# A change to a kernel

A Trainium2 kernel in Tile for eight cores. Each change is traced through the code before it is run; then its result is given, and at the end why.

## The inputs

From the reference program:

~~~python
D_MODEL = 1024
BATCH = 1
SEQ = 512
DEPTH = 2
EXPAND = 2
D_INNER = EXPAND * D_MODEL
D_POOL = D_INNER // 2
D_SB = D_INNER - D_POOL
POOL_WINDOWS = (2, 4, 8, 16)
N_POOL_GROUPS = len(POOL_WINDOWS)
POOL_GROUP = D_POOL // N_POOL_GROUPS
SB_HEAD_DIM = 64
SB_HEADS = D_SB // SB_HEAD_DIM
SB_BLOCK = 128
CONV_WIDTH = 3
D_CONV = D_INNER
D_IN_EVEN = D_POOL + 3 * D_SB + D_INNER
D_IN_ODD = 3 * D_CONV + D_INNER
N_EVEN = (DEPTH + 1) // 2
N_ODD = DEPTH // 2
EPS = 1e-6
kernel_name = "hybrid_pool_stickbreak_shortconv_adaln"
_drawn_inputs = setup_float32
def setup_float32(seed: int = 0) -> dict:
    key = jax.random.key(0)
    ks = jax.random.split(key, 16)
    f32 = jnp.float32
    D = D_MODEL
    nrm = lambda k, shp, sc: jax.random.normal(k, shp, f32) * sc
    return {
        "x": nrm(ks[0], (BATCH, SEQ, D), 1.0),
        "c": nrm(ks[1], (BATCH, D), 1.0),
        "norm_g": 1.0 + nrm(ks[2], (DEPTH, D), 0.02),
        "ada_w": nrm(ks[3], (DEPTH, D, 3 * D), 0.1 * D ** -0.5),
        "ada_b": nrm(ks[4], (DEPTH, 3 * D), 0.01),
        "even_w_in": nrm(ks[5], (N_EVEN, D, D_IN_EVEN), D ** -0.5),
        "pool_w": nrm(ks[6], (N_EVEN, N_POOL_GROUPS, POOL_GROUP, POOL_GROUP), POOL_GROUP ** -0.5),
        "pool_scale": 1.0 + nrm(ks[7], (N_EVEN, D_POOL), 0.02),
        "even_w_out": nrm(ks[8], (N_EVEN, D_INNER, D), D_INNER ** -0.5),
        "odd_w_in": nrm(ks[9], (N_ODD, D, D_IN_ODD), D ** -0.5),
        "conv_w": nrm(ks[10], (N_ODD, CONV_WIDTH, D_CONV), CONV_WIDTH ** -0.5),
        "conv_b": nrm(ks[11], (N_ODD, D_CONV), 0.01),
        "odd_w_out": nrm(ks[12], (N_ODD, D_INNER, D), D_INNER ** -0.5),
        "final_g": 1.0 + nrm(ks[13], (D,), 0.02),
    }
def setup_float32(seed=0):
    import zlib
    import numpy as np
    out = dict(_drawn_inputs(seed))
    spreads = {}
    factors = {'ada_b': 2.971, 'pool_scale': 19.607, 'conv_b': 25.831, 'final_g': 7.533}
    for name, (base, spread) in spreads.items():
        noise = np.random.default_rng([zlib.crc32(name.encode()), seed]).standard_normal(out[name].shape)
        drawn = base * np.exp(spread * noise) if base else spread * noise
        out[name] = __import__('jax').numpy.asarray(drawn.astype(out[name].dtype))
    for name, factor in factors.items():
        out[name] = (out[name] * factor).astype(out[name].dtype)
    return out
def setup_inputs():
    return {k: jnp.asarray(v).astype(jnp.bfloat16) for k, v in setup_float32(0).items()}
~~~

## The kernel

This version passes the check below.

~~~python
import numpy as np
import ml_dtypes
import concourse.bass as bass
from concourse import mybir
from concourse.libnrt import get_dma_mask_from_physical
from concourse.replica_groups import PhysicalAddress, logical_to_physical_core_id
BF = mybir.dt.bfloat16
F32 = mybir.dt.float32
A = mybir.AluOpType
F = mybir.ActivationFunctionType
G = [list(range(8))]
PAIRS = [[(0, 1), (2, 3), (4, 5), (6, 7)], [(0, 4), (1, 5), (2, 6), (3, 7)]]
EPS = 1e-6
P = 128
C8 = ("core_a", "core_b", "hbm")
def input_shard_spec():
    return {
        "c": (None, C8),
        "ada_w": (None, C8, None),
        "pool_scale": (None, C8),
        "pool_w": (None, ("core_a", "core_b"), None, "hbm"),
        "conv_w": (None, None, C8),
        "conv_b": (None, C8),
        "odd_w_out": (None, C8, None),
    }
def const_tables():
    i = np.arange(P)
    ident = np.eye(P)
    tri = np.where(i[:, None] >= i[None, :], -1.0, 0.0)
    ones = -np.ones((P, P))
    mask = np.where(i[:, None] >= i[None, :], -30000.0, 0.0)
    mean = np.full((P, P), 1.0 / 1024)
    cb = np.concatenate([ident, tri, ones, mask, mean], axis=1).astype(ml_dtypes.bfloat16)
    blk = (i[:, None] % 32 == i[None, :] % 32).astype(np.float32)
    pools = []
    for w in (2, 4, 8, 16):
        t, s = i[:, None], i[None, :]
        band = (t <= s) & (t > s - w)
        d0 = np.where(band, 1.0 / np.minimum(s + 1, w), 0.0) - np.eye(P)
        d = np.where(band, 1.0 / w, 0.0) - np.eye(P)
        s16 = np.arange(16)[None, :]
        cor = np.where((t - P) > s16 - w, 1.0 / w, 0.0)
        pools.append(np.concatenate([d0, d, cor], axis=1))
    pt = np.stack(pools).astype(ml_dtypes.bfloat16)
    return cb, blk, pt
def kernel(tc, ins, outs):
    nc = tc.nc
    x = ins["x"]
    out = outs[0]
    cb_np, blk_np, pt_np = const_tables()
    cb_d = nc.inline_tensor(cb_np, name="cb_tab")
    blk_d = nc.inline_tensor(blk_np, name="blk_tab")
    pt_d = nc.inline_tensor(pt_np, name="pt_tab")
    with tc.sbuf_pool(name="sb", bufs=1) as sb, tc.psum_pool(name="ps", bufs=4) as pp:
        def ps(name, dt=F32, tag="w"):
            return pp.tile([P, 512 if dt == F32 else 1024], dt, name=name, tag=tag)
        ada_r = [sb.tile([P, 8, n], F32, name=f"ada_r{n}") for n in (16, 32)]
        pr = [[[sb.tile([P, 8, 64], BF, name=f"pr{l}{h}{b}") for b in range(4)] for h in range(2)] for l in range(2)]
        h1_r = [sb.tile([P, 8, 256], BF, name=f"h1_r{h}") for h in range(2)]
        fin_r = [sb.tile([P, 8, 256], BF, name=f"fin_r{h}") for h in range(2)]
        bufs = [*ada_r, *[t for l in pr for h in l for t in h], *h1_r, *fin_r]
        def after(ld, inst):
            if inst is not None:
                tc.add_manual_dep(ld.ins, inst.ins.name, mybir.DependencyInfo(mybir.DependencyClass.Sync, mybir.DependencyReason.DATA), reason="pace loads")
        def dma(dst, src, eng=None, gate=None):
            after((eng or nc.sync).dma_start(out=dst, in_=src), gate)
        def load(name, shape, src, eng=None, gate=None):
            t = sb.tile(shape, BF, name=name)
            dma(t[:], src, eng, gate)
            return t
        def load_x(i, eng=None, gate=None):
            return load(f"x{i}", [P, 1024], x[0, i * P:(i + 1) * P, :], eng, gate)
        nc.scalar.preload_act_table_set("exp_and_others")
        cc_ = load("ccol", [P, 1], ins["c"][:, :].rearrange("o p -> p o"), nc.scalar)
        cb = sb.tile([P, 5 * P], BF, name="cb")
        dma(cb[:, 0:P], cb_d[:, 0:P], nc.scalar)
        ident, tri, ones, maskm, mean = (cb[:, k * P:(k + 1) * P] for k in range(5))
        xt = [load_x(0)]
        adaw = sb.tile([P, 2, 3072], BF, name="adaw")
        dma(adaw[:, 0, 0:2048], ins["ada_w"][0, :, 0:2048])
        xt.append(load_x(1))
        vec = sb.tile([73, P], BF, name="vec")
        dma(vec[0:48, :], ins["ada_b"][:, :].rearrange("l (j p) -> (l j) p", p=P), nc.scalar)
        dma(vec[48:64, :], ins["norm_g"][:, :].rearrange("l (k p) -> (l k) p", p=P), nc.scalar)
        pid = nc.sync.partition_id()
        grp = pid // 2
        w0 = ins["even_w_in"][0].rearrange("(k p) n -> p k n", p=P)
        wq = load("wq", [P, 8, P], w0[:, :, bass.ds(pid * P + 1024, P)])
        dma(vec[64:65, :], ins["pool_scale"][:, :], nc.gpsimd)
        dma(vec[65:71, :], ins["conv_w"][0].rearrange("j (i p) -> (j i) p", p=P), nc.gpsimd)
        dma(cb[:, P:], cb_d[:, P:], nc.gpsimd)
        dma(vec[71:73, :], ins["conv_b"][:, :].rearrange("o (i p) -> (o i) p", p=P), nc.gpsimd)
        th = sb.tile([P, 1], F32, name="th")
        nc.scalar.activation(th[:], cc_[:], F.Tanh, scale=0.5)
        tc1 = sb.tile([P, 1], F32, name="tc1")
        nc.vector.tensor_scalar(out=tc1[:], in0=th[:], scalar1=0.5, scalar2=0.5, op0=A.mult, op1=A.add)
        sc = sb.tile([P, 1], BF, name="sc")
        nc.vector.tensor_tensor(out=sc[:], in0=tc1[:], in1=cc_[:], op=A.mult)
        mhalf = sb.tile([P, 1], F32, name="mhalf")
        nc.vector.memset(mhalf[:], -0.5)
        onesf = sb.tile([32, P], F32, name="onesf")
        nc.vector.memset(onesf[:], 1.0)
        warm = sb.tile([P, 512], BF, name="warm")
        nc.vector.memset(warm[:], 0.0)
        wps = ps("warm")
        for _ in range(9):
            nc.tensor.matmul(wps[:], lhsT=warm[:, 0:P], rhs=warm[:], start=True, stop=True)
        for t in fin_r:
            nc.vector.memset(t[:], 0.0)
        def rsqrt(name, ms, mul):
            n = ms.shape[1]
            p = ms.shape[0]
            t = sb.tile([p, n], F32, name=name + "_t")
            nc.vector.tensor_scalar(out=t[:], in0=ms, scalar1=mul, scalar2=EPS, op0=A.mult, op1=A.add)
            r = sb.tile([p, n], F32, name=name + "_r")
            nc.gpsimd.tensor_tensor(out=r[:], in0=t[:], in1=mhalf[0:p, :].to_broadcast([p, n]), op=A.pow)
            return r
        with tc.collective(replica_groups=G, shared_outs=[b[:] for b in bufs], sems=24) as cc0, tc.manual_schedule():
            st_ = {"i": 0}
            def send(dst, src, **kw):
                s = cc0.sems[st_["i"]]
                st_["i"] += 1
                cc0.remote_dma_broadcast_einops(dst[:], src, remote_sem=s, **kw)
                cc0.wait_inc(s, 16, acquire=[dst[:]])
            def gather(dst, src):
                send(dst, src, repeat="R p f -> S p R f")
            def a2a(dst, src):
                send(dst, src, rearrange="R p (S t) -> S p R t")
            def ada_part(name, cols, dst):
                pm = ps("pm" + name)
                n = len(cols)
                for j, (l, c) in enumerate(cols):
                    nc.tensor.matmul(pm[:, j:j + 1], lhsT=adaw[:, l, c * P:(c + 1) * P], rhs=sc[:, 0:1], start=(j == 0), stop=(j == n - 1))
                m = sb.tile([P, n], F32, name="m" + name)
                i = nc.vector.tensor_copy(m[:], pm[:, 0:n])
                gather(dst, m[:])
                return i
            def ada_sum(name, dst, bias):
                n = dst.shape[2]
                t = sb.tile([P, n], F32, name="as" + name)
                nc.vector.tensor_reduce(out=t[:], in_=dst[:].rearrange("p r j -> p j r"), axis=mybir.AxisListType.X, op=A.add)
                for o, b in bias:
                    w = b.shape[1]
                    nc.vector.tensor_tensor(out=t[:, o:o + w], in0=t[:, o:o + w], in1=b, op=A.add)
                return t
            def warm_pe(n):
                for _ in range(n):
                    nc.tensor.matmul(wps[:], lhsT=warm[:, 0:P], rhs=warm[:], start=True, stop=True)
            hT = [sb.tile([P, 8, 256], BF, name=f"hT{h}") for h in range(2)]
            xns = [sb.tile([P, 1024], BF, name=f"xn{i}") for i in range(4)]
            sss = [sb.tile([P, 1], F32, name=f"ss{i}") for i in range(4)]
            rss = {}
            def stats(i):
                nc.scalar.activation(xns[i][:], xt[i][:], F.Square, accum_out=sss[i][:])
            def rstd_x(i):
                rss[i] = rsqrt(f"r0{i}", sss[i][:], 1.0 / 1024)
            def norm_x(i):
                nc.vector.tensor_scalar(out=xns[i][:], in0=xt[i][:], scalar1=rss[i][:, 0:1], scalar2=None, op0=A.mult)
            def trans_x(i, xp):
                for k in range(8):
                    nc.tensor.transpose(xp[k % 2][:, (k // 2) * 256 + (i % 2) * P:(k // 2) * 256 + (i % 2 + 1) * P], xns[i][:, k * P:(k + 1) * P], ident)
            def modulate(h, xp):
                for k in range(8):
                    src = xp[k % 2][:, (k // 2) * 256:(k // 2 + 1) * 256]
                    if k % 2 == 0:
                        nc.vector.tensor_scalar(out=hT[h][:, k, :], in0=src, scalar1=a0[:, k:k + 1], scalar2=sh0[:, k:k + 1], op0=A.mult, op1=A.add)
                    else:
                        nc.scalar.activation(hT[h][:, k, :], src, F.Identity, scale=a0[:, k:k + 1], bias=sh0[:, k:k + 1])
            stats(0)
            stats(1)
            nc.scalar.preload_act_table_set("softplus")
            xp0 = [ps(f"xp0{b}", BF) for b in range(2)]
            rstd_x(0)
            norm_x(0)
            ada_sent = ada_part("0", [(0, c) for c in range(16)], ada_r[0])
            trans_x(0, xp0)
            rstd_x(1)
            vps = ps("vps", BF)
            nc.tensor.transpose(vps[:, 0:73], vec[:, :], ident[0:73, 0:73])
            vt = sb.tile([P, 73], F32, name="vt")
            nc.vector.tensor_copy(vt[:], vps[:, 0:73])
            ab, ng = vt[:, 0:48], vt[:, 48:64]
            psc, cw, cbias = vt[:, 64:65], vt[:, 65:71], vt[:, 71:73]
            nc.vector.tensor_scalar(out=vt[:, 64:73], in0=vt[:, 64:73], scalar1=0.5, scalar2=None, op0=A.mult)
            norm_x(1)
            warm_pe(2)
            trans_x(1, xp0)
            wk = load("wk", [P, 8, P], w0[:, :, bass.ds(pid * P + 2048, P)], gate=ada_sent)
            xt.append(load_x(2))
            xt.append(load_x(3))
            wu = load("wu", [P, 8, 256], w0[:, :, bass.ds(grp * 256, 256)])
            wg = load("wg", [P, 2, P], ins["pool_w"][0, 0].rearrange("(t p) n -> p t n", p=P))
            wvu = sb.tile([P, 8, 256], BF, name="wvu")
            dma(wvu[:, :, 0:P], w0[:, :, bass.ds(pid * P + 3072, P)])
            wgp = load("wgp", [P, 8, P], w0[:, :, bass.ds(pid * P + 4096, P)])
            wgs = load("wgs", [P, 8, P], w0[:, :, bass.ds(pid * P + 5120, P)])
            dma(adaw[:, 0, 2048:3072], ins["ada_w"][0, :, 2048:3072])
            dma(adaw[:, 1, :], ins["ada_w"][1])
            pt = load("pt", [P, 272], pt_d[bass.ds(grp, 1), :, :].rearrange("o p n -> (o p) n"))
            wo0 = sb.tile([P, 2, 1024], BF, name="wo0")
            for s in range(2):
                dma(wo0[:, s, :], ins["even_w_out"][0, bass.ds(pid * P + s * 1024, P), :])
            xo = load("xo", [32, 2, 1024], x[0].rearrange("(h s) d -> s h d", h=2)[bass.ds(pid * 32, 32)])
            as0 = ada_sum("0", ada_r[0], [(0, ab[:, 0:16])])
            sh0 = as0[:, 0:8]
            a0 = sb.tile([P, 8], F32, name="a0")
            nc.vector.scalar_tensor_tensor(out=a0[:], in0=as0[:, 8:16], scalar=1.0, in1=ng[:, 0:8], op0=A.add, op1=A.mult)
            modulate(0, xp0)
            kT = sb.tile([P, 512], BF, name="kT")
            vu = sb.tile([P, 4, 256], BF, name="vu")
            qT = [None, None]
            GRP = [[[(0, 0, 256), (1, 256, 128)]],
                   [[(0, 0, 256), (1, 256, 256)], [(2, 0, 256), (3, 256, 128)]]]
            def proj0(name, w, h):
                t = ps(name)
                for k in range(8):
                    nc.tensor.matmul(t[:, 0:256], lhsT=w[:, k, :], rhs=hT[h][:, k, :], start=(k == 0), stop=(k == 7))
                return t
            def qk(h):
                pq = proj0(f"pq{h}", wq, h)
                qT[h] = sb.tile([P, 256], BF, name=f"qT{h}")
                nc.vector.tensor_scalar(out=qT[h][:], in0=pq[:, 0:256], scalar1=0.125, scalar2=None, op0=A.mult)
                pk = proj0(f"pk{h}", wk, h)
                nc.vector.tensor_copy(kT[:, h * 256:(h + 1) * 256], pk[:, 0:256])
            zps = {}
            def scores(h):
                for gi, g in enumerate(GRP[h]):
                    W = g[-1][1] + g[-1][2]
                    t = sb.tile([P, 2, W], BF, name=f"sp{h}{gi}")
                    zs = [ps(f"z{h}{gi}{hd}", tag="z") for hd in range(2)]
                    for kt, c0, wd in g:
                        for hd in range(2):
                            hp = slice(hd * 64, hd * 64 + 64)
                            nc.tensor.matmul(zs[hd][:, c0:c0 + wd], lhsT=kT[hp, kt * P:(kt + 1) * P], rhs=qT[h][hp, 256 - wd:256], start=(kt == g[0][0]), stop=(kt == g[-1][0] and kt < 2 * h), tile_position=(hd * 64, 0))
                    for hd in range(2):
                        diag = [c0 for kt, c0, wd in g if kt >= 2 * h]
                        for c0 in diag:
                            nc.tensor.matmul(zs[hd][:, c0:c0 + P], lhsT=ident, rhs=maskm, start=False, stop=(c0 == diag[-1]))
                        nc.scalar.activation(t[:, hd, :], zs[hd][:, 0:W], F.Softplus)
                        zps[h, gi, hd] = zs[hd]
                    sp[h, gi] = t
            sp = {}
            def weights(h):
                flat = [(gi, t) for gi, g in enumerate(GRP[h]) for t in g]
                res = []
                for gi, g in enumerate(GRP[h]):
                    W = g[-1][1] + g[-1][2]
                    at = sb.tile([P, 2, W], BF, name=f"at{h}{gi}")
                    for hd in range(2):
                        af = zps[h, gi, hd]
                        mms = [(0, W, tri, sp[h, gi][:, hd, 0:W])]
                        for kt, c0, wd in g:
                            for gj, (k2, c2, w2) in flat:
                                if k2 > kt:
                                    mms.append((c0 + wd - w2, w2, ones, sp[h, gj][:, hd, c2:c2 + w2]))
                        for mi, (c0, wd, lt, rh) in enumerate(mms):
                            nc.tensor.matmul(af[:, c0:c0 + wd], lhsT=lt, rhs=rh, start=False, stop=(mi == len(mms) - 1), skip_group_check=True)
                        nc.scalar.activation(at[:, hd, :], af[:, 0:W], F.Exp)
                    res.append(at)
                return res
            def attend(h, at, g2):
                po = ps(f"po{h}")
                flat = [(gi, t) for gi, g in enumerate(GRP[h]) for t in g]
                for hd in range(2):
                    for fi, (gi, (kt, c0, wd)) in enumerate(flat):
                        nc.tensor.matmul(po[hd * 64:hd * 64 + 64, 256 - wd:256], lhsT=vu[:, kt, hd * 64:hd * 64 + 64], rhs=at[gi][:, hd, c0:c0 + wd], start=(fi == 0), stop=(fi == len(flat) - 1), tile_position=(0, hd * 64))
                y = sb.tile([P, 256], BF, name=f"ysb{h}")
                nc.vector.scalar_tensor_tensor(out=y[:], in0=po[:, 0:256], scalar=0.5, in1=g2[:], op0=A.mult, op1=A.mult)
                return y
            def values(h):
                for i in range(2):
                    pv = ps(f"pv{h}{i}")
                    for k in range(8):
                        nc.tensor.matmul(pv[:, 0:256], lhsT=hT[h][:, k, i * P:(i + 1) * P], rhs=wvu[:, k, :], start=(k == 0), stop=(k == 7))
                    nc.vector.tensor_copy(vu[:, 2 * h + i, :], pv[:, 0:256])
            def silu2(name, pg):
                t = sb.tile([P, 256], BF, name="th" + name, tag="tht", bufs=3)
                nc.scalar.activation(t[:], pg[:, 0:256], F.Tanh, scale=0.5)
                g = sb.tile([P, 256], BF, name="g2" + name, tag="g2", bufs=4)
                nc.vector.scalar_tensor_tensor(out=g[:], in0=t[:], scalar=1.0, in1=pg[:, 0:256], op0=A.add, op1=A.mult)
                return g
            def pool(h, g2):
                yp = ps(f"yp{h}")
                for i in range(2):
                    st = 2 * h + i
                    dm = pt[:, 0:P] if st == 0 else pt[:, P:2 * P]
                    nc.tensor.matmul(yp[:, i * P:(i + 1) * P], lhsT=vu[:, st, P:256], rhs=dm, start=(i == 0), stop=False)
                    if st > 0:
                        nc.tensor.matmul(yp[:, i * P:i * P + 16], lhsT=vu[:, st - 1, P:256], rhs=pt[:, 256:272], start=False, stop=(i == 1))
                y = sb.tile([P, 256], BF, name=f"ypool{h}")
                nc.vector.scalar_tensor_tensor(out=y[:], in0=yp[:, 0:256], scalar=psc, in1=g2[:], op0=A.mult, op1=A.mult)
                return y
            def partial_mm(l, wo, y, s, tiles):
                for b in range(4):
                    for d in range(2):
                        dt = PAIRS[l][b][d]
                        nc.tensor.matmul(tiles[b][:, d * 256:(d + 1) * 256], lhsT=wo[:, s, dt * P:(dt + 1) * P], rhs=y[:], start=(d == 0 and s == 0), stop=(d == 1 and s == 1))
                    if s == 1:
                        yield b
            def partial_send(l, h, b, t, gate):
                inst = None
                pb = sb.tile([P, 8, 2, 32], BF, name=f"pb{l}{h}{b}", tag=f"pb{b}", bufs=2)
                for d in range(2):
                    dt = PAIRS[l][b][d]
                    dst = pb[:, :, d, :]
                    src = t[:, d * 256:(d + 1) * 256].rearrange("p (s t) -> p s t", t=32)
                    if b % 2 == 0:
                        inst = nc.vector.tensor_scalar(out=dst, in0=src, scalar1=gate[:, dt:dt + 1], scalar2=None, op0=A.mult)
                    else:
                        inst = nc.scalar.activation(dst, src, F.Identity, scale=gate[:, dt:dt + 1])
                a2a(pr[l][h][b], pb[:].rearrange("p s d t -> p (s d t)"))
                return inst
            def partial_first(l, h, wo, y):
                tiles = [ps(f"op{l}{h}{b}", tag="z") for b in range(4)]
                for _ in partial_mm(l, wo, y, 0, tiles):
                    pass
                return tiles
            def partial_second(l, h, wo, y, tiles, gate):
                inst = None
                for b in partial_mm(l, wo, y, 1, tiles):
                    inst = partial_send(l, h, b, tiles[b], gate)
                return inst
            def out_partial(l, h, wo, ys, gate):
                inst = None
                for b in range(4):
                    t = ps(f"op{l}{h}{b}")
                    for d in range(2):
                        dt = PAIRS[l][b][d]
                        for s in range(2):
                            nc.tensor.matmul(t[:, d * 256:(d + 1) * 256], lhsT=wo[:, s, dt * P:(dt + 1) * P], rhs=ys[s][:], start=(d == 0 and s == 0), stop=(d == 1 and s == 1))
                    inst = partial_send(l, h, b, t, gate)
                return inst
            hi, lo = [None, None], [None, None]
            mids = {}
            def mid_sum(h):
                S = ps(f"S{h}")
                for dt in range(8):
                    nc.tensor.matmul(S[:, dt * 32:(dt + 1) * 32], lhsT=xo[:, h, dt * P:(dt + 1) * P], rhs=ident[0:32, 0:32], start=(dt == 0), stop=False)
                for b in range(4):
                    for r in range(8):
                        nc.tensor.matmul(S[:, b * 64:(b + 1) * 64], lhsT=ident, rhs=pr[0][h][b][:, r, :], start=False, stop=(b == 3 and r == 7))
                sq = sb.tile([P, 256], BF, name=f"sq{h}")
                nc.scalar.activation(sq[:], S[:, 0:256], F.Square)
                xa = sb.tile([P, 8, 32], BF, name=f"xa{h}")
                nc.vector.tensor_tensor(out=xa[:], in0=S[:, 0:256].rearrange("p (d t) -> p d t", t=32), in1=a1[:].unsqueeze(2).to_broadcast([P, 8, 32]), op=A.mult)
                hi[h] = sb.tile([P, 256], BF, name=f"hi{h}")
                nc.scalar.copy(hi[h][:], S[:, 0:256])
                mids[h] = S, sq, xa
            def mid_norm(h):
                S, sq, xa = mids[h]
                mp = ps(f"mp{h}")
                for dt in range(8):
                    nc.tensor.matmul(mp[0:32, 0:1], lhsT=sq[:, dt * 32:(dt + 1) * 32], rhs=mean[:, 0:1], start=(dt == 0), stop=(dt == 7))
                rt = rsqrt(f"r1{h}", mp[0:32, 0:1], 1.0)
                dg = sb.tile([32, 32], F32, name=f"dg{h}")
                nc.vector.tensor_scalar(out=dg[:], in0=ident[0:32, 0:32], scalar1=rt[:, 0:1], scalar2=None, op0=A.mult)
                mids[h] = S, xa, dg
            def mid_send(h):
                S, xa, dg = mids[h]
                rb = ps(f"rb{h}")
                nc.tensor.matmul(rb[:, 0:32], lhsT=onesf[:], rhs=dg[:], start=True, stop=True)
                r = rb[:, 0:32]
                hm = sb.tile([P, 8, 32], BF, name=f"hm{h}")
                nc.vector.tensor_tensor(out=hm[:], in0=xa[:], in1=r.unsqueeze(1).to_broadcast([P, 8, 32]), op=A.mult)
                nc.vector.tensor_tensor(out=hm[:], in0=hm[:], in1=sh1.unsqueeze(2).to_broadcast([P, 8, 32]), op=A.add)
                gather(h1_r[h], hm[:].rearrange("p a t -> p (a t)"))
                lo[h] = sb.tile([P, 256], BF, name=f"lo{h}")
                nc.vector.tensor_tensor(out=lo[h][:], in0=S[:, 0:256], in1=hi[h][:], op=A.subtract)
            cu = [sb.tile([P, 2 + 512], BF, name=f"cu{i}") for i in range(2)]
            for i in range(2):
                nc.vector.memset(cu[i][:, 0:2], 0.0)
            def proj1(name, w, i, h):
                t = ps(name)
                for k in range(8):
                    nc.tensor.matmul(t[:, 0:256], lhsT=w[:, k, i * P:(i + 1) * P], rhs=h1_r[h][:, :, k * 32:(k + 1) * 32], start=(k == 0), stop=(k == 7))
                return t
            def layer1(h, i, hooks=()):
                def run(k):
                    if k < len(hooks) and hooks[k]:
                        hooks[k]()
                n = f"{h}{i}"
                pc = proj1("pc" + n, wgc, i, h)
                gc = sb.tile([P, 256], BF, name="gc" + n, tag="gc", bufs=2)
                nc.scalar.copy(gc[:], pc[:, 0:256])
                run(0)
                pu_ = proj1("pu1" + n, w1u, i, h)
                o = 2 + h * 256
                nc.vector.tensor_tensor(out=cu[i][:, o:o + 256], in0=pu_[:, 0:256], in1=gc[:], op=A.mult)
                t0 = sb.tile([P, 256], BF, name="t0" + n, tag="t0", bufs=2)
                t1 = sb.tile([P, 256], F32, name="t1" + n, tag="t1", bufs=2)
                t2 = sb.tile([P, 256], BF, name="t2" + n, tag="t2", bufs=2)
                nc.vector.tensor_scalar(out=t0[:], in0=cu[i][:, o:o + 256], scalar1=cw[:, 4 + i:5 + i], scalar2=cbias[:, i:i + 1], op0=A.mult, op1=A.add)
                nc.vector.scalar_tensor_tensor(out=t1[:], in0=cu[i][:, o - 1:o + 255], scalar=cw[:, 2 + i:3 + i], in1=t0[:], op0=A.mult, op1=A.add)
                nc.vector.scalar_tensor_tensor(out=t2[:], in0=cu[i][:, o - 2:o + 254], scalar=cw[:, i:i + 1], in1=t1[:], op0=A.mult, op1=A.add)
                run(1)
                g = silu2("1" + n, proj1("pg1" + n, wgt, i, h))
                cs = sb.tile([P, 256], BF, name="cs" + n, tag="cs", bufs=2)
                nc.vector.tensor_tensor(out=cs[:], in0=t2[:], in1=g[:], op=A.mult)
                run(2)
                pb = proj1("pb1" + n, wgb, i, h)
                y = sb.tile([P, 256], BF, name="y1" + n)
                nc.vector.tensor_tensor(out=y[:], in0=pb[:, 0:256], in1=cs[:], op=A.mult)
                return y
            fos = {}
            def to_root(h, fo):
                sem = cc0.sems[st_["i"]]
                st_["i"] += 1
                for arm in tc.SwitchCoreId([mybir.EngineType.Pool]):
                    rank = arm.logical % 8
                    phys = [logical_to_physical_core_id(arm.logical - rank + r, arm.node_id_4) for r in range(8)]
                    root = PhysicalAddress.from_phys(phys[0], node_id=arm.node_id_4)
                    masks = [get_dma_mask_from_physical(p_, phys[0]) for p_ in phys]
                    cc0.remote_dma(fin_r[h][:, rank, :], fo[:], remote_sem=sem, pid=root.pnc, routing_id=root.rid, dma_engine_mask=masks[rank])
                    if rank == 0:
                        cc0.wait_inc(sem, sum(m.bit_count() for m in masks), acquire=[fin_r[h][:]])
            def fin(h):
                S = ps(f"T{h}")
                srcs = [hi[h][:, dt * 32:(dt + 1) * 32] for dt in range(8)] + [lo[h][:, dt * 32:(dt + 1) * 32] for dt in range(8)]
                dts = list(range(8)) * 2
                for b in (0, 1, 2, 3):
                    for r in range(8):
                        for d in range(2):
                            srcs.append(pr[1][h][b][:, r, d * 32:(d + 1) * 32])
                            dts.append(PAIRS[1][b][d])
                n = len(srcs)
                last = {dt // 2: i for i, dt in enumerate(dts)}
                first = {}
                for i, dt in enumerate(dts):
                    first.setdefault(dt // 2, i)
                for ki, (s, dt) in enumerate(zip(srcs, dts)):
                    q, j = dt // 2, dt % 2
                    nc.tensor.matmul(S[q * 32:(q + 1) * 32, j * P:(j + 1) * P], lhsT=s, rhs=ident, start=(first[q] == ki), stop=(last[q] == ki), tile_position=(0, q * 32))
                s1 = sb.tile([P, 1], F32, name=f"s1{h}")
                junk = sb.tile([P, 256], BF, name=f"junk{h}")
                nc.scalar.activation(junk[:], S[:, 0:256], F.Square, accum_out=s1[:])
                xf = sb.tile([P, 256], F32, name=f"xf{h}")
                nc.vector.tensor_tensor(out=xf[:], in0=S[:, 0:256], in1=fg[:], op=A.mult)
                fos[h] = s1, xf
            def fin_norm(h):
                s1, xf = fos[h]
                mp = ps(f"mq{h}")
                nc.tensor.matmul(mp[:, 0:1], lhsT=blk[:], rhs=s1[:], start=True, stop=True)
                r = rsqrt(f"r2{h}", mp[:, 0:1], 1.0 / 1024)
                fo = sb.tile([P, 256], BF, name=f"fo{h}")
                nc.vector.tensor_scalar(out=fo[:], in0=xf[:], scalar1=r[:, 0:1], scalar2=None, op0=A.mult)
                to_root(h, fo)
            def store(h):
                for q in range(4):
                    dst = out[0, h * 256:(h + 1) * 256, q * 256:(q + 1) * 256].rearrange("(r t) f -> t r f", t=32)
                    (nc.sync, nc.scalar)[q % 2 if h else 0].dma_start(out=dst, in_=fin_r[h][q * 32:(q + 1) * 32, :, :])
            qk(0)
            stats(2)
            stats(3)
            rstd_x(2)
            scores(0)
            nc.scalar.preload_act_table_set("exp_and_others")
            norm_x(2)
            rstd_x(3)
            wut = [sb.tile([P, 1024], BF, name=f"wut{t}") for t in range(2)]
            for t in range(2):
                pu = ps(f"pu{t}", BF)
                for k in range(8):
                    nc.tensor.transpose(pu[:, k * P:(k + 1) * P], wu[:, k, t * P:(t + 1) * P], ident)
                nc.vector.tensor_copy(wut[t][:], pu[:])
            norm_x(3)
            at0 = weights(0)
            xp1 = [ps(f"xp1{b}", BF) for b in range(2)]
            trans_x(2, xp1)
            trans_x(3, xp1)
            modulate(1, xp1)
            for b in range(2):
                pw = ps(f"pw{b}")
                for k4 in range(4):
                    k = b * 4 + k4
                    for t in range(2):
                        nc.tensor.matmul(pw[:, k4 * P:(k4 + 1) * P], lhsT=wut[t][:, k * P:(k + 1) * P], rhs=wg[:, t, :], start=(t == 0), stop=(t == 1))
                nc.vector.tensor_copy(wvu[:, b * 4:(b + 1) * 4, P:2 * P], pw[:].rearrange("p (k n) -> p k n", k=4))
            values(0)
            ada_part("1", [(0, c) for c in range(16, 24)] + [(1, c) for c in range(24)], ada_r[1])
            gpa = proj0("gpa", wgp, 0)
            g2p = silu2("p0", gpa)
            gsa = proj0("gsa", wgs, 0)
            g2s = silu2("s0", gsa)
            nc.scalar.preload_act_table_set("softplus")
            y_s = attend(0, at0, g2s)
            y_p = pool(0, g2p)
            qk(1)
            scores(1)
            as1 = ada_sum("1", ada_r[1], [(0, ab[:, 16:24]), (8, ab[:, 24:48])])
            sh1 = as1[:, 8:16]
            gate0 = sb.tile([P, 8], F32, name="gate0")
            nc.vector.tensor_scalar(out=gate0[:], in0=as1[:, 0:8], scalar1=1.0, scalar2=None, op0=A.add)
            gate1 = sb.tile([P, 8], F32, name="gate1")
            nc.vector.tensor_scalar(out=gate1[:], in0=as1[:, 24:32], scalar1=1.0, scalar2=None, op0=A.add)
            a1 = sb.tile([P, 8], F32, name="a1")
            nc.vector.scalar_tensor_tensor(out=a1[:], in0=as1[:, 16:24], scalar=1.0, in1=ng[:, 8:16], op0=A.add, op1=A.mult)
            o0a = out_partial(0, 0, wo0, [y_p, y_s], gate0)
            nc.scalar.preload_act_table_set("exp_and_others")
            w1s = ins["odd_w_in"][0].rearrange("(k p) n -> p k n", p=P)
            w1 = [None] * 4
            for m in (1, 2, 3, 0):
                w1[m] = load(f"w1_{m}", [P, 8, 256], w1s[:, :, bass.ds(pid * 256 + m * 2048, 256)], gate=o0a if m == 1 else None)
            wgb, wgc, w1u, wgt = w1
            values(1)
            gpb = proj0("gpb", wgp, 1)
            g2p = silu2("p1", gpb)
            mid_sum(0)
            gsb = proj0("gsb", wgs, 1)
            g2s = silu2("s1", gsb)
            mid_norm(0)
            y_p = pool(1, g2p)
            at1 = weights(1)
            mid_send(0)
            y_s = attend(1, at1, g2s)
            o0b = out_partial(0, 1, wo0, [y_p, y_s], gate0)
            wo1 = load("wo1", [P, 2, 1024], ins["odd_w_out"][0].rearrange("(s p) n -> p s n", p=P), gate=o0b)
            fg = sb.tile([P, 256], BF, name="fg")
            for q in range(4):
                dma(fg[q * 32:(q + 1) * 32, :], ins["final_g"][q * 256:(q + 1) * 256].partition_broadcast(32))
            blk = sb.tile([P, P], F32, name="blk")
            dma(blk[:], blk_d[:, :])
            def fin0():
                fin(0)
            ya = [layer1(0, 0, [None, lambda: mid_sum(1), lambda: mid_norm(1)])]
            tl = []
            def early():
                mid_send(1)
                tl.extend(partial_first(1, 0, wo1, ya[0]))
            ya.append(layer1(0, 1, [early]))
            yb = [layer1(1, 0, [lambda: partial_second(1, 0, wo1, ya[1], tl, gate1)])]
            tb = []
            def firstb():
                fin(0)
                tb.extend(partial_first(1, 1, wo1, yb[0]))
            yb.append(layer1(1, 1, [firstb, None, lambda: fin_norm(0)]))
            partial_second(1, 1, wo1, yb[1], tb, gate1)
            store(0)
            fin(1)
            fin_norm(1)
            store(1)
~~~

## The check

Each version is built for the chip and then run in the instruction-level simulator with its race detector on. The run must end, and the outputs must be finite and agree with the reference within bounds. A version can fail by a data race, a semaphore race, a deadlock, NaN or inf, wrong values, a read of memory that it has not written, or a refusal by the build. The simulator fills memory that was never written with NaN and refuses most reads of bytes that still belong to an earlier tile. Tile gives a tile its slot at its first write; tiles of one tag take their slots in the order in which the code first writes them, while other ready work may be reordered; a deadlock over slots is found when the kernel is built.

## Change 1, to the kernel above

~~~diff
--- before.py
+++ after.py
@@ -82,20 +82,17 @@
         vec = sb.tile([73, P], BF, name="vec")
         dma(vec[0:48, :], ins["ada_b"][:, :].rearrange("l (j p) -> (l j) p", p=P), nc.scalar)
         dma(vec[48:64, :], ins["norm_g"][:, :].rearrange("l (k p) -> (l k) p", p=P), nc.scalar)
+        dma(vec[64:65, :], ins["pool_scale"][:, :], nc.scalar)
+        dma(vec[65:71, :], ins["conv_w"][0].rearrange("j (i p) -> (j i) p", p=P), nc.scalar)
+        dma(vec[71:73, :], ins["conv_b"][:, :].rearrange("o (i p) -> (o i) p", p=P), nc.scalar)
         pid = nc.sync.partition_id()
         grp = pid // 2
         w0 = ins["even_w_in"][0].rearrange("(k p) n -> p k n", p=P)
         wq = load("wq", [P, 8, P], w0[:, :, bass.ds(pid * P + 1024, P)])
-        dma(vec[64:65, :], ins["pool_scale"][:, :], nc.gpsimd)
-        dma(vec[65:71, :], ins["conv_w"][0].rearrange("j (i p) -> (j i) p", p=P), nc.gpsimd)
-        dma(cb[:, P:], cb_d[:, P:], nc.gpsimd)
-        dma(vec[71:73, :], ins["conv_b"][:, :].rearrange("o (i p) -> (o i) p", p=P), nc.gpsimd)
+        dma(cb[:, P:], cb_d[:, P:])
         th = sb.tile([P, 1], F32, name="th")
-        nc.scalar.activation(th[:], cc_[:], F.Tanh, scale=0.5)
         tc1 = sb.tile([P, 1], F32, name="tc1")
-        nc.vector.tensor_scalar(out=tc1[:], in0=th[:], scalar1=0.5, scalar2=0.5, op0=A.mult, op1=A.add)
         sc = sb.tile([P, 1], BF, name="sc")
-        nc.vector.tensor_tensor(out=sc[:], in0=tc1[:], in1=cc_[:], op=A.mult)
         mhalf = sb.tile([P, 1], F32, name="mhalf")
         nc.vector.memset(mhalf[:], -0.5)
         onesf = sb.tile([32, P], F32, name="onesf")
@@ -105,8 +102,6 @@
         wps = ps("warm")
         for _ in range(9):
             nc.tensor.matmul(wps[:], lhsT=warm[:, 0:P], rhs=warm[:], start=True, stop=True)
-        for t in fin_r:
-            nc.vector.memset(t[:], 0.0)
         def rsqrt(name, ms, mul):
             n = ms.shape[1]
             p = ms.shape[0]
@@ -148,12 +143,19 @@
                     nc.tensor.matmul(wps[:], lhsT=warm[:, 0:P], rhs=warm[:], start=True, stop=True)
             hT = [sb.tile([P, 8, 256], BF, name=f"hT{h}") for h in range(2)]
             xns = [sb.tile([P, 1024], BF, name=f"xn{i}") for i in range(4)]
-            sss = [sb.tile([P, 1], F32, name=f"ss{i}") for i in range(4)]
+            sss = [sb.tile([P, 2], F32, name=f"ss{i}") for i in range(4)]
             rss = {}
             def stats(i):
-                nc.scalar.activation(xns[i][:], xt[i][:], F.Square, accum_out=sss[i][:])
+                xi, xo_, ss = xt[i], xns[i], sss[i]
+                nc.scalar.activation(xo_[:, 0:512], xi[:, 0:512], F.Square, scale=1.0 / 32, accum_out=ss[:, 0:1])
+                nc.vector.scalar_tensor_tensor(out=xo_[:, 512:], in0=xi[:, 512:], scalar=1.0 / 1024, in1=xi[:, 512:], op0=A.mult, op1=A.mult, accum_out=ss[:, 1:2])
             def rstd_x(i):
-                rss[i] = rsqrt(f"r0{i}", sss[i][:], 1.0 / 1024)
+                ss = sss[i]
+                t = sb.tile([P, 1], F32, name=f"rt{i}")
+                nc.vector.tensor_scalar(out=t[:], in0=ss[:, 0:1], scalar1=ss[:, 1:2], scalar2=EPS, op0=A.add, op1=A.add)
+                r = sb.tile([P, 1], F32, name=f"rx{i}")
+                nc.gpsimd.tensor_tensor(out=r[:], in0=t[:], in1=mhalf[:], op=A.pow)
+                rss[i] = r
             def norm_x(i):
                 nc.vector.tensor_scalar(out=xns[i][:], in0=xt[i][:], scalar1=rss[i][:, 0:1], scalar2=None, op0=A.mult)
             def trans_x(i, xp):
@@ -167,13 +169,16 @@
                     else:
                         nc.scalar.activation(hT[h][:, k, :], src, F.Identity, scale=a0[:, k:k + 1], bias=sh0[:, k:k + 1])
             stats(0)
-            stats(1)
-            nc.scalar.preload_act_table_set("softplus")
+            rstd_x(0)
+            nc.scalar.activation(th[:], cc_[:], F.Tanh, scale=0.5)
+            nc.vector.tensor_scalar(out=tc1[:], in0=th[:], scalar1=0.5, scalar2=0.5, op0=A.mult, op1=A.add)
+            nc.vector.tensor_tensor(out=sc[:], in0=tc1[:], in1=cc_[:], op=A.mult)
             xp0 = [ps(f"xp0{b}", BF) for b in range(2)]
-            rstd_x(0)
             norm_x(0)
             ada_sent = ada_part("0", [(0, c) for c in range(16)], ada_r[0])
             trans_x(0, xp0)
+            stats(1)
+            nc.scalar.preload_act_table_set("softplus")
             rstd_x(1)
             vps = ps("vps", BF)
             nc.tensor.transpose(vps[:, 0:73], vec[:, :], ident[0:73, 0:73])
@@ -187,12 +192,12 @@
             trans_x(1, xp0)
             wk = load("wk", [P, 8, P], w0[:, :, bass.ds(pid * P + 2048, P)], gate=ada_sent)
             xt.append(load_x(2))
+            wgp = load("wgp", [P, 8, P], w0[:, :, bass.ds(pid * P + 4096, P)])
             xt.append(load_x(3))
             wu = load("wu", [P, 8, 256], w0[:, :, bass.ds(grp * 256, 256)])
             wg = load("wg", [P, 2, P], ins["pool_w"][0, 0].rearrange("(t p) n -> p t n", p=P))
             wvu = sb.tile([P, 8, 256], BF, name="wvu")
             dma(wvu[:, :, 0:P], w0[:, :, bass.ds(pid * P + 3072, P)])
-            wgp = load("wgp", [P, 8, P], w0[:, :, bass.ds(pid * P + 4096, P)])
             wgs = load("wgs", [P, 8, P], w0[:, :, bass.ds(pid * P + 5120, P)])
             dma(adaw[:, 0, 2048:3072], ins["ada_w"][0, :, 2048:3072])
             dma(adaw[:, 1, :], ins["ada_w"][1])
@@ -291,7 +296,7 @@
                 nc.vector.scalar_tensor_tensor(out=y[:], in0=yp[:, 0:256], scalar=psc, in1=g2[:], op0=A.mult, op1=A.mult)
                 return y
             def partial_mm(l, wo, y, s, tiles):
-                for b in range(4):
+                for b in (0, 2, 1, 3):
                     for d in range(2):
                         dt = PAIRS[l][b][d]
                         nc.tensor.matmul(tiles[b][:, d * 256:(d + 1) * 256], lhsT=wo[:, s, dt * P:(dt + 1) * P], rhs=y[:], start=(d == 0 and s == 0), stop=(d == 1 and s == 1))
@@ -304,7 +309,7 @@
                     dt = PAIRS[l][b][d]
                     dst = pb[:, :, d, :]
                     src = t[:, d * 256:(d + 1) * 256].rearrange("p (s t) -> p s t", t=32)
-                    if b % 2 == 0:
+                    if b in ((0, 1) if l else (0, 2)):
                         inst = nc.vector.tensor_scalar(out=dst, in0=src, scalar1=gate[:, dt:dt + 1], scalar2=None, op0=A.mult)
                     else:
                         inst = nc.scalar.activation(dst, src, F.Identity, scale=gate[:, dt:dt + 1])
@@ -417,9 +422,10 @@
                 S = ps(f"T{h}")
                 srcs = [hi[h][:, dt * 32:(dt + 1) * 32] for dt in range(8)] + [lo[h][:, dt * 32:(dt + 1) * 32] for dt in range(8)]
                 dts = list(range(8)) * 2
-                for b in (0, 1, 2, 3):
+                for b2 in (0, 1):
                     for r in range(8):
-                        for d in range(2):
+                        for d in range(4):
+                            b, d = 2 * (d % 2) + b2, d // 2
                             srcs.append(pr[1][h][b][:, r, d * 32:(d + 1) * 32])
                             dts.append(PAIRS[1][b][d])
                 n = len(srcs)
@@ -450,11 +456,14 @@
                     (nc.sync, nc.scalar)[q % 2 if h else 0].dma_start(out=dst, in_=fin_r[h][q * 32:(q + 1) * 32, :, :])
             qk(0)
             stats(2)
-            stats(3)
             rstd_x(2)
+            gpa = proj0("gpa", wgp, 0)
+            gpc = sb.tile([P, 256], BF, name="gpc")
+            nc.vector.tensor_copy(gpc[:], gpa[:, 0:256])
             scores(0)
             nc.scalar.preload_act_table_set("exp_and_others")
             norm_x(2)
+            stats(3)
             rstd_x(3)
             wut = [sb.tile([P, 1024], BF, name=f"wut{t}") for t in range(2)]
             for t in range(2):
@@ -462,8 +471,11 @@
                 for k in range(8):
                     nc.tensor.transpose(pu[:, k * P:(k + 1) * P], wu[:, k, t * P:(t + 1) * P], ident)
                 nc.vector.tensor_copy(wut[t][:], pu[:])
+            for t in fin_r:
+                nc.gpsimd.memset(t[:], 0.0)
             norm_x(3)
             at0 = weights(0)
+            g2p = silu2("p0", gpc)
             xp1 = [ps(f"xp1{b}", BF) for b in range(2)]
             trans_x(2, xp1)
             trans_x(3, xp1)
@@ -475,16 +487,14 @@
                     for t in range(2):
                         nc.tensor.matmul(pw[:, k4 * P:(k4 + 1) * P], lhsT=wut[t][:, k * P:(k + 1) * P], rhs=wg[:, t, :], start=(t == 0), stop=(t == 1))
                 nc.vector.tensor_copy(wvu[:, b * 4:(b + 1) * 4, P:2 * P], pw[:].rearrange("p (k n) -> p k n", k=4))
+            qk(1)
             values(0)
             ada_part("1", [(0, c) for c in range(16, 24)] + [(1, c) for c in range(24)], ada_r[1])
-            gpa = proj0("gpa", wgp, 0)
-            g2p = silu2("p0", gpa)
             gsa = proj0("gsa", wgs, 0)
             g2s = silu2("s0", gsa)
             nc.scalar.preload_act_table_set("softplus")
             y_s = attend(0, at0, g2s)
             y_p = pool(0, g2p)
-            qk(1)
             scores(1)
             as1 = ada_sum("1", ada_r[1], [(0, ab[:, 16:24]), (8, ab[:, 24:48])])
             sh1 = as1[:, 8:16]
@@ -532,8 +542,9 @@
             def firstb():
                 fin(0)
                 tb.extend(partial_first(1, 1, wo1, yb[0]))
-            yb.append(layer1(1, 1, [firstb, None, lambda: fin_norm(0)]))
+            yb.append(layer1(1, 1, [firstb]))
             partial_second(1, 1, wo1, yb[1], tb, gate1)
+            fin_norm(0)
             store(0)
             fin(1)
             fin_norm(1)
~~~

### Trace

1. Hunks in order.
 - Three `vec` loads move from the gpsimd queue to scalar, and `cb[:, P:]` moves to sync. The `th`/`tc1`/`sc` instructions leave the preamble.
 - The vector memset of `fin_r` leaves the preamble.
 - `sss` becomes [P,2]. `stats` splits over ScalarE and VectorE, and `rstd_x` gets its own tiles.
 - The start is reordered: `rstd_x(0)`, then `th`/`tc1`/`sc`, with `stats(1)` later.
 - The `wgp` load moves earlier.
 - `partial_mm` visits b as 0,2,1,3, and the engine choice in `partial_send` depends on l.
 - The summand order in `fin` changes.
 - `gpa` and a copy `gpc` move before `scores(0)`. `stats(3)` moves, `fin_r` is memset on gpsimd, `silu2("p0", gpc)` follows `weights(0)`, and `qk(1)` precedes `values(0)`.
 - `fin_norm(0)` moves after `partial_second(1, 1, ...)`.

2. Loads. Does each row of `vec` still have a writer? Rows 0:48, 48:64, 64:65, 65:71 and 71:73 give 73 rows with no gap, and sources and destinations are all BF, so no cast requires the gpsimd queue. `cb` columns 128:640 are written by the sync load before `maskm`, `tri`, `ones` or `mean` is read. These are ordinary tracked loads.

3. `sc`. The new order is Tanh to `th`, `tensor_scalar` to `tc1`, `tensor_tensor` to `sc`, then `ada_part`. All three writes precede the read, under the same names. `exp_and_others` is still active, and the Trainium skill lists tanh in that set.

4. `stats(i)`. ScalarE computes (x/32)^2 = x²/1024 over columns 0:512 and sums into `ss[:, 0:1]`. VectorE computes (x·1/1024)·x over 512:1024 and sums into `ss[:, 1:2]`. `rstd_x` forms ss0 + ss1 + EPS and raises it to -0.5, which equals the old mean plus EPS. Both columns are F32 with four-byte starts and separate bytes. The two halves of `xns` do not overlap. `norm_x` overwrites all of `xns` on VectorE after `rss`, which depends on both accumulators. The two tensor inputs are the same slice, so their start quadrants agree.

5. Does `accum_out` on `scalar_tensor_tensor` add, with op1 mult? The printed lines do not state the accumulator's operation. The code intends a sum, and the builder's handling is not shown; this remains a residual uncertainty.

6. PSUM tag "w", four slots. First writes at the start: `wps`, `pm0`, `xp00`, `xp01`, then `vps`. `wps` is held until `warm_pe(2)`. `vps` needs `pm0` released, and that follows from `tensor_copy(m...)`, which needs only earlier matmuls. No cycle. Next, `pq0`, `pk0` and `gpa` each have a VectorE copy as their last reader. `gpc` releases `gpa` before the `pu` tiles. `xp10` and `xp11` are live until `modulate(1)`, leaving two slots, and nothing else opens between `trans_x(2)` and `modulate`. `pw0`, `pw1`, `pq1`, `pk1` and the `pv` tiles each drain singly.

7. `gpc`. `silu2` reads `pg[:, 0:256]`, and `gpc` is [P,256], fully written by the copy. Tanh runs after `weights(0)`, with the exp set loaded since the preload after `scores(0)`. The "g2" tag order remains p0, s0, p1, s1, and `pool(0, g2p)` and `attend(0, at0, g2s)` use the right names. `wgp` is loaded before `gpa`.

8. `qk(1)`. It reads `hT[1]`, filled by `modulate(1, xp1)` above it, and writes `kT` columns 256:512 and `qT[1]`. `scores(0)` reads only `kT` columns 0:256. `scores(1)` comes later and finds its operands. Its four z tiles need the two z tiles of `scores(0)`, released by the Exp in `weights(0)`, which is already issued.

9. `partial_mm` in order 0,2,1,3. `partial_first` writes each tile with start at d=0, s=0; d=1 lands in clear bits of the same bank and overwrites. `partial_second` adds s=1 and stops at d=1. The first-write order of the z tiles changes alike for both calls. The second set of four needs the first set evacuated, and `partial_second(1, 0, ...)` is traced in `layer1(1,0)`, before `firstb`. Sends take `cc0.sems` indices in program order, identical on every core. The total is 2 ada + 16 pr + 2 h1 + 2 root = 22, within 24. Engine choice: l=1 puts b 0,1 on vector and 2,3 on scalar, while l=0 keeps 0,2 on vector.

10. `fin` order. For b2=0, the loop values d=0..3 give (b,d) = (0,0), (2,0), (0,1), (2,1); b2=1 gives (1,0), (3,0), (1,1), (3,1). Reassigning `d` inside the body does not disturb the iterator. All eight pairs appear for every r. With PAIRS[1], the b2=0 dts are 0,2,4,6 and the b2=1 dts are 1,3,5,7. `first` still falls on the `hi` entries with dt 0,2,4,6. Each start clears its own quadrant, and dt odd follows into clear columns. `last` is recomputed from the list. Sums are unchanged.

11. `fin_r` memset. On non-root cores it is the only writer before `store`, and it still precedes it, so no unwritten bytes are read. On the root, can a peer's `remote_dma(fin_r[h][:, rank, :], ...)` land before the root's memset, now that it lies inside the collective? On the root's Pool, the memsets precede the pow of `rsqrt("r10", ...)` in `mid_norm(0)`. The Trainium skill states that the GpSimd queue is strict FIFO and that an instruction completes only when all eight cores finish, so the pow's completion implies the memset's. The pow feeds `dg`, `rb`, `hm` and then `gather(h1_r[0], ...)`. Every peer waits on that gather before `proj1`, whose results lead through `ya`, `pr[1]` and `fin` to `to_root`. The chain covers `fin_r[0]` and `fin_r[1]`. This suspicion closes on causality, not on the entry of the collective. The operand is SBUF, legal for Pool.

12. `fin_norm(0)` late. `fos[0]` and `blk` are ready. Its sends now come after those of `partial_second(1, 1, ...)`, so rank 0's `wait_inc` no longer sits before sends that peers need. `store(0)` still follows it, and `T0` is released by `xf` and the Square.

13. Weighing. Indices, slots and send order all hold. The riskiest new access is the in-collective memset of `fin_r`, closed by the Pool order through `rsqrt("r10")` and `gather(h1_r[h], ...)`. What remains is the unprinted meaning of `accum_out` and any builder rule on local writes to shared buffers. The forecast is a pass.

Verdict before the run: it passes the check (chance of passing: 79 in 100).

### Result

The version passed the check.

## Why change 1 passed

A near version read memory that it had not written, or went out of bounds:

~~~text
concourse.bass_interp.WorkerFailure: Worker process crashed during simulation: 2 (exit code 1), 4 (exit code 1), 5 (exit code 1), 6 (exit code 1), 7 (exit code 1), 8 (exit code 1)
Worker 2 raised RuntimeError: Attempt to read data for sbuf tensor fin_r0_120 (id: 26) accessed memory that's uninitialized
(The other workers' errors are in this exception's `raised`, and on stderr.)
~~~

From that version to this one:

~~~diff
--- before.py
+++ after.py
@@ -472,4 +472,6 @@
                     nc.tensor.transpose(pu[:, k * P:(k + 1) * P], wu[:, k, t * P:(t + 1) * P], ident)
                 nc.vector.tensor_copy(wut[t][:], pu[:])
+            for t in fin_r:
+                nc.gpsimd.memset(t[:], 0.0)
             norm_x(3)
             at0 = weights(0)
~~~

The easiest place to break was the zero fill of `fin_r`. `store(h)` runs on every core and reads all of `fin_r[h][q * 32:(q + 1) * 32, :, :]`. `to_root` pushes into rank 0 only, and only the arm with `rank == 0` declares `wait_inc` on it. On the other seven cores nothing but a local fill ever writes those bytes.

Change 1 removes `nc.vector.memset(t[:], 0.0)` from the preamble and adds `nc.gpsimd.memset(t[:], 0.0)` after the `wut` copies. The near version differs only by lacking that loop, and its run stopped on worker 2 with `fin_r0_120` "accessed memory that's uninitialized". The message names only the tensor; in the code the only reads of `fin_r[0]` are the DMAs of `store(0)`. The deciding rule, that reading unwritten bytes is refused, comes from the message.

The later fill must also not erase rows already delivered to rank 0. On Pool it stands before the `A.pow` of `mid_norm(0)`, whose result feeds `gather(h1_r[0], ...)`. Every peer needs that gather before `proj1`, and so before `to_root`. In-order Pool issue alone would not prove the fill finished, since Q7 cores drift; but each core does its share in order, and both operands start at partition 0. The h=0 pow covers only 32 partitions, but a Pool instruction completes only when all eight cores have signalled, idle ones by a dummy request, so whatever waits for the pow's completion comes after the fill on every core. The detector reported nothing.

On a chip. No chip run of this version is shown, and a pass in the simulator leaves that open.

The trace in hindsight. The forecast was right; step 11 decided it, naming the seven non-root cores' only writer and the chain to the peers. Step 11's "so the pow's completion implies the memset's" stands: the warning on the Trainium skill's GPSIMD page, that consecutive Pool instructions are not a barrier between Q7 cores, concerns a later Pool instruction that reads another core's bytes, while here the consumer waits for the pow's completion, which needs all eight cores. Step 12's "rank 0's `wait_inc` no longer sits before sends that peers need" is true of the order of the lines but false as a gain: by default that call executes nothing and holds no engine, so it never blocked them. The pass settles step 5's doubt about `accum_out` for the simulator's values, and step 13's doubt about a builder rule on local writes to shared buffers. Step 5 rested on an unprinted meaning. The 22 of 24 semaphores recount correctly.

To carry over. When a change moves the zero fill of a buffer that peers write on one root core but every core stores, check that the fill still precedes the store on non-root cores and the first remote write on the root.
